# A change to a kernel

A Trainium2 kernel in Tile. Each change is traced through the code before it is run; then its result is given, and at the end why.

## The inputs

From the reference program:

~~~python
D_MODEL = 2048
BATCH = 1
SEQ = 256
DEPTH = 1
HEAD_DIM = 128
N_GDN_HEADS = 8
N_MOBA_HEADS = 8
GDN_WIDTH = N_GDN_HEADS * HEAD_DIM
MOBA_WIDTH = N_MOBA_HEADS * HEAD_DIM
MIX_WIDTH = GDN_WIDTH + MOBA_WIDTH
IN_PROJ_WIDTH = 4 * GDN_WIDTH + 2 * N_GDN_HEADS + 3 * MOBA_WIDTH
GDN_CONV = 4
GDN_CHUNK = 64
MOBA_BLOCK = 256
MOBA_TOPK = 3
MOBA_Q_CHUNK = 64
REL_BUCKETS = 32
REL_MAX_DIST = 128
MEM_LEN = 256
N_XATTN_HEADS = 4
XATTN_WIDTH = N_XATTN_HEADS * HEAD_DIM
D_FF = 5632
FFN_CONV = 3
EPS = 1e-6
NEG = -1e30
kernel_name = "hybrid_gdn_moba_parallel_heads"
_drawn_inputs = setup_inputs
def setup_inputs(seed: int = 0) -> dict:
    key = jax.random.key(seed)
    ks = jax.random.split(key, 24)
    f32 = jnp.float32
    L = DEPTH
    def nrm(k, shape, scale):
        return jax.random.normal(k, shape, f32) * scale
    def gain(k, shape):
        return 1.0 + 0.02 * jax.random.normal(k, shape, f32)
    dt = jnp.exp(jax.random.uniform(ks[6], (L, N_GDN_HEADS), f32, math.log(1e-3), math.log(1e-1)))
    return {
        "x": nrm(ks[0], (BATCH, SEQ, D_MODEL), 1.0),
        "mem": nrm(ks[1], (BATCH, MEM_LEN, D_MODEL), 1.0),
        "mix_norm_g": gain(ks[2], (L, D_MODEL)),
        "w_in": nrm(ks[3], (L, D_MODEL, IN_PROJ_WIDTH), D_MODEL ** -0.5),
        "gdn_conv_w": nrm(ks[4], (L, GDN_CONV, 3 * GDN_WIDTH), GDN_CONV ** -0.5),
        "gdn_a_log": jnp.log(jax.random.uniform(ks[5], (L, N_GDN_HEADS), f32, 1.0, 16.0)),
        "gdn_dt_bias": dt + jnp.log(-jnp.expm1(-dt)),
        "gdn_norm_g": gain(ks[7], (L, HEAD_DIM)),
        "moba_norm_g": gain(ks[8], (L, HEAD_DIM)),
        "rel_bias": nrm(ks[9], (REL_BUCKETS, N_MOBA_HEADS), 0.5),
        "w_out": nrm(ks[10], (L, MIX_WIDTH, D_MODEL), MIX_WIDTH ** -0.5),
        "xattn_norm_g": gain(ks[11], (L, D_MODEL)),
        "mem_norm_g": gain(ks[12], (L, D_MODEL)),
        "w_xq": nrm(ks[13], (L, D_MODEL, XATTN_WIDTH), D_MODEL ** -0.5),
        "w_xkv": nrm(ks[14], (L, D_MODEL, 2 * XATTN_WIDTH), D_MODEL ** -0.5),
        "w_xo": nrm(ks[15], (L, XATTN_WIDTH, D_MODEL), XATTN_WIDTH ** -0.5),
        "ffn_norm_g": gain(ks[16], (L, D_MODEL)),
        "w_gate": nrm(ks[17], (L, D_MODEL, D_FF), D_MODEL ** -0.5),
        "w_up": nrm(ks[18], (L, D_MODEL, D_FF), D_MODEL ** -0.5),
        "ffn_conv_w": nrm(ks[19], (L, FFN_CONV, D_FF), FFN_CONV ** -0.5),
        "ffn_conv_b": nrm(ks[20], (L, D_FF), 0.02),
        "w_down": nrm(ks[21], (L, D_FF, D_MODEL), D_FF ** -0.5),
        "final_norm_g": gain(ks[22], (D_MODEL,)),
    }
def setup_inputs(seed=0):
    import zlib
    import numpy as np
    out = dict(_drawn_inputs(seed))
    spreads = {}
    factors = {'gdn_norm_g': 7.919,
     'moba_norm_g': 4.496,
     'xattn_norm_g': 8.0,
     'mem_norm_g': 8.0,
     'ffn_norm_g': 4.76,
     'ffn_conv_b': 6.715,
     'final_norm_g': 2.829}
    for name, (base, spread) in spreads.items():
        noise = np.random.default_rng([zlib.crc32(name.encode()), seed]).standard_normal(out[name].shape)
        drawn = base * np.exp(spread * noise) if base else spread * noise
        out[name] = __import__('jax').numpy.asarray(drawn.astype(out[name].dtype))
    for name, factor in factors.items():
        out[name] = (out[name] * factor).astype(out[name].dtype)
    return out
~~~

## The kernel

This version passes the check below. Parts that the changes do not touch are left out, as marked.

~~~python
import math
from contextlib import ExitStack
import numpy as np
import concourse.bass as bass
import concourse.tile as tile
from concourse import mybir
from concourse._compat import with_exitstack
F32 = mybir.dt.float32
F32R = mybir.dt.float32r
AF = mybir.ActivationFunctionType
OP = mybir.AluOpType
AX = mybir.AxisListType
P = 128
S = 256
D = 2048
KT = D // P
H = 8
XH = 4
FB = 44
HB = FB // 2
NB = D // 512
EPS = 1e-6
NEG = -1e30
SCALE = 128 ** -0.5
REL_MAX = 128
ZW = (400, 384, 256)
ZH = ((0, 3), (3, 6), (6, 8))
G_MIX, G_MEM, G_X, G_F = 0, 16, 32, 48
G_GDN, G_MOBA, C_GDN, C_FFN, B_FFN = 64, 65, 66, 66 + 96, 66 + 96 + 132
SMALL = B_FFN + FB
K_ID, K_TRI, K_NEG, K_M32, K_REV, K_X = 0, 128, 256, 384, 512, 640
CONST = 1152
TW = 260
SEM, MARGIN, BACKLOG = 0.2, 0.25, 4.0
class Plan:
    def __init__(self):
        self.t = {"pe": 0.0, "act": 0.0, "dve": 0.0, "pool": 0.0, "dma": 0.0}
        self.cur, self.table = None, None
    @property
    def now(self):
        return self.t["pe"]
    def op(self, eng, cost):
        c, start = self.cur, self.t[eng]
        if c is not None:
            start = max(start, c.end + (SEM if c.eng != eng else 0.0))
        self.t[eng] = start + cost
        if c is not None:
            c.end, c.eng = start + cost, eng
    def dma(self, size):
        c, start = self.cur, max(self.t["dma"], self.now)
        if c is not None:
            start = max(start, c.end + SEM)
        self.t["dma"] = start + 0.25 + size / 380e3
        if c is not None:
            c.end, c.eng = self.t["dma"] + 2.2, "dma"
        return self.t["dma"] + 2.2
    def wait(self, t):
        self.t["pe"] = max(self.t["pe"], t)
class Engine:
    def __init__(self, plan, name, eng):
        self.plan, self.name, self.eng = plan, name, eng
    def __getattr__(self, fn):
        f = getattr(self.eng, fn)
        def call(o, *a, **k):
            n = 1
            for d in o.shape[1:]:
                n *= d
            r = f(o, *a, **k)
            if fn == "dma_start":
                self.due = self.plan.dma(4 * n * o.shape[0])
            else:
                self.plan.op(self.name, self.cost(fn, n, a))
            return r
        return call
    def cost(self, fn, n, a):
        if self.name == "pe":
            if fn == "transpose":
                return 0.11
            return n / 2400 + 0.002 if a[0].dtype == F32R else max(0.215, n / 600)
        if self.name == "act":
            if a[1] in (AF.Silu, AF.Exp) and a[1] != self.plan.table:
                self.plan.table = a[1]
                return 1.5 + n / 1200
            return 0.12 + n / 1200
        if self.name == "pool":
            return 0.15 + n / 400
        fast = fn in ("tensor_copy", "tensor_scalar")
        return 0.07 + n / (1500 if fast else 950)
class Slots:
    def __init__(self, plan, tiles, spare=0):
        self.plan, self.spare = plan, spare
        self.free = [[0.0, t] for t in tiles]
    def pop(self, spare=0):
        ok = [f for f in self.free if f[0] <= self.plan.now]
        if len(ok) <= spare:
            return None
        f = min(ok, key=lambda f: f[0])
        self.free.remove(f)
        return f[1]
    def get(self):
        t = self.pop(self.spare)
        while t is None:
            yield
            t = self.pop(self.spare)
        return t
    def put(self, t):
        c = self.plan.cur
        self.free.append([(c.end if c is not None else self.plan.now) + SEM, t])
class Job:
    def __init__(self, gen, end):
        self.gen, self.end, self.eng = gen, end, None
class Jobs:
    def __init__(self, plan):
        self.plan, self.jobs = plan, []
    def add(self, gen, wait=0.0):
        self.jobs.append(Job(gen, self.plan.now + wait))
    def tick(self):
        p = self.plan
        for j in list(self.jobs):
            if p.now < j.end + MARGIN or max(p.t["act"], p.t["dve"]) > p.now + BACKLOG:
                continue
            was, p.cur = p.cur, j
            try:
                next(j.gen)
            except StopIteration:
                self.jobs.remove(j)
            p.cur = was
    def idle(self):
        self.plan.t["pe"] += 0.2
        self.tick()
        assert self.plan.now < 5000, "jobs wait for each other"
    def drain(self):
        while self.jobs:
            self.idle()
class Unit:
    def __init__(self, n, ticks, after=None):
        self.n, self.ticks, self.after = n, ticks, after
@with_exitstack
def layer_kernel(ctx: ExitStack, tc: tile.TileContext, ins, out):
    nc = tc.nc
    p0 = ctx.enter_context(tc.tile_pool(name="p0", bufs=1))
    psum = ctx.enter_context(tc.tile_pool(name="ps", bufs=1, space=bass.MemoryType.PSUM))
    dram = ctx.enter_context(tc.tile_pool(name="dr", bufs=1, space=bass.MemoryType.DRAM))
    pm_stack = ExitStack()
    pm = pm_stack.enter_context(tc.tile_pool(name="pm", bufs=1))
    ctx.enter_context(tc.manual_schedule())
    plan = Plan()
    act, vec, pool, pe, sp = (Engine(plan, n, e) for n, e in (
        ("act", nc.scalar), ("dve", nc.vector), ("pool", nc.gpsimd), ("pe", nc.tensor), ("sp", nc.sync)))
    def mm(o, l, r, start=True, stop=True):
        pe.matmul(o, l, r, start=start, stop=stop)
    def stt(o, a, s, b, op0, op1, **kw):
        vec.scalar_tensor_tensor(o, a, s, b, op0=op0, op1=op1, **kw)
    cst = p0.tile([P, 512], F32, name="cst")
    ident, tri, negm, m32 = (cst[:, i:i + P] for i in (K_ID, K_TRI, K_NEG, K_M32))
    sml = p0.tile([P, SMALL], F32, name="sml")
    ones = p0.tile([P, P], F32, name="ones")
    pw = p0.tile([P, 8], F32, name="pw")
    NRAW, NRING, LA = 3, 4, 3
    raw = [p0.tile([P, 2048], F32, name=f"raw{i}") for i in range(NRAW)]
    hi = [p0.tile([P, 1024], F32R, name=f"hi{i}") for i in range(NRING)]
    lo = [p0.tile([P, 1024], F32R, name=f"lo{i}") for i in range(NRING)]
    xT = p0.tile([P, KT, 512], F32R, name="xT")
    T = Slots(plan, [p0.tile([P, 256], F32, name=f"t{i}") for i in range(14)])
    PADS = Slots(plan, [p0.tile([P, TW], F32, name=f"pad{i}") for i in range(3)])
    stats = p0.tile([P, 640], F32, name="stats")
    T5 = Slots(plan, [p0.tile([P, 512], F32, name=f"tt{i}") for i in range(4)])
    banks = [psum.tile([P, 512], F32, name=f"bank{i}") for i in range(8)]
    acc = Slots(plan, banks)
    aux = Slots(plan, [], spare=2)
    aux.free = acc.free
    jobs = Jobs(plan)
    def now(slots):
        t = slots.pop()
        while t is None:
            jobs.idle()
            t = slots.pop()
        return t
    _n = [0]
    def stat(w, tag=None):
        _n[0] += w
        assert _n[0] <= 640
        return stats[:, _n[0] - w:_n[0]]
    units, pairs = [], []
    def pair(ap, us):
        for k, u in enumerate(us):
            u.pair, u.off = len(pairs), sum(v.n for v in us[:k])
            units.append(u)
        pairs.append((ap, us))
    state = {"dma": 0, "prep": 0}
    def load_pair():
        i = state["dma"]
        if i < len(pairs):
            ap, us = pairs[i]
            n = sum(u.n for u in us)
            sp.dma_start(raw[i % NRAW][:, :n], ap)
            state[i] = sp.due
            state["dma"] = i + 1
    def prep():
# ... lines 200 to 207 left out
        vec.tensor_tensor(l, src, h.bitcast(F32), op=OP.subtract)
# ... lines 209 to 226 left out
    def w_units(src, k0, k1, box, evac):
        def tick(ks):
            def f(u):
                if ks[0] == k0:
                    if k0 == 0:
                        box["ps"] = now(acc)
                ps = box["ps"]
                for k in ks:
                    a = u.hi[:, (k - k0) * P:(k - k0 + 1) * P]
                    b = u.lo[:, (k - k0) * P:(k - k0 + 1) * P]
                    xk = src(k)
                    mm(ps, a, xk, start=k == 0, stop=False)
                    mm(ps[:, :256], b, xk[:, :256], start=False, stop=k == KT - 1)
            return f
        ks = list(range(k0, k1))
        return Unit((k1 - k0) * P, [tick(ks[i:i + 2]) for i in range(0, len(ks), 2)],
                    after=(lambda: evac(box["ps"])) if k1 == KT else None)
    def w_block(src, evac):
        box = {}
        return [w_units(src, 0, 8, box, evac), w_units(src, 8, 16, box, evac)]
    def s_unit(src, ks, cols, box, first, last, evac):
        def tick(k):
            def f(u):
                if first and k == ks[0]:
                    box["ps"] = [now(acc), now(acc)]
                i = ks.index(k)
                a, b = u.hi[:, i * cols:(i + 1) * cols], u.lo[:, i * cols:(i + 1) * cols]
                xs = src(k)
                for tb in range(2):
                    ps = box["ps"][tb][:, :cols]
                    xh, xl = xs[:, tb * P:(tb + 1) * P], xs[:, 256 + tb * P:256 + (tb + 1) * P]
                    mm(ps, xh, a, start=first and i == 0, stop=False)
                    mm(ps, xl, a, start=False, stop=False)
                    mm(ps, xh, b, start=False, stop=last and i == len(ks) - 1)
            return f
        return Unit(len(ks) * cols, [tick(k) for k in ks],
                    after=(lambda: evac(box["ps"])) if last else None)
    def s_block(src, kts, cols, evac):
        box = {}
        g = [kts[i:i + 2] for i in range(0, len(kts), 2)]
        return [s_unit(src, k, cols, box, k is g[0], k is g[-1], evac) for k in g]
    def rstd_of(ss, n, w, tag=None):
        r = stat(w, tag)
        vec.tensor_scalar(r, ss, 1.0 / n, EPS, op0=OP.mult, op1=OP.add)
        pool.tensor_tensor(r, r, pw[:, :w], op=OP.pow)
        return r
    def split(dst, ps, g=None):
        h, l = dst[:, :256], dst[:, 256:]
        if g is None:
            act.activation(h, ps, AF.Copy)
            vec.tensor_tensor(l, ps, h.bitcast(F32), op=OP.subtract)
        else:
            act.activation(h, ps, AF.Copy, scale=g)
            stt(l, ps, g, h.bitcast(F32), OP.mult, OP.subtract)
    def gcol(base, k):
        return sml[:, base + k:base + k + 1]
    xr = pm.tile([P, 2, D], F32, tag="C", name="xr")
    xin = ins["x"].rearrange("(b p) d -> p b d", p=P)
    for tb in range(2):
        sp.dma_start(xr[:, tb], xin[:, tb])
    act.dma_start(cst, ins["cst"][:, :512])
    act.dma_start(sml, ins["small"])
    alb = stat(16, "alb")
    pool.dma_start(alb, bass.AP(tensor=ins["alb"].tensor, offset=ins["alb"].offset, ap=[[0, P], [1, 16]]))
    relb = p0.tile([33, 8], F32, name="relb")
    hot_t, rev_t = T5.pop(), T.pop()
    hot, rev = hot_t[:33, :384], rev_t[:, :P]
    pool.dma_start(rev, ins["cst"][:, K_REV:K_REV + P])
# ... lines 295 to 300 left out
    AB = pm.tile([P, H, 1024], F32, tag="AB", name="AB")
    ED = p0.tile([P, 4096], F32, tag="E", name="ED")
    mv = ED[:, :2048].rearrange("p (b c) -> p b c", b=2)
    BT = ED[:, 2048:].rearrange("p (h c) -> p h c", h=H)
    def Dt(h):
        return AB[:, h, :512]
    def Lt(h):
        return AB[:, h, 512:]
    box = {}
    beta = [stat(2, f"beta{h}") for h in range(H)]
    gst = [stat(20, f"gst{h}") for h in range(H)]
    done = {"L": 0, "Q": 0, "U": 0, "T": False, "bt": False, "oT": 0, "oTm": 0, "d": 0, "mk": 0}
    def when(key, ap):
        while key not in box:
            jobs.idle()
        return ap()
    def xs(ver):
        return lambda k: when((ver, k), lambda: xT[:, k, :])
    def z_evac(n):
        def f(ps):
            h0, h1 = ZH[n]
            c0 = 16 if n == 0 else 0
            if n == 0:
                ba = stat(32, "ba")
                box["ba"] = ba
                for tb in range(2):
                    vec.tensor_copy(ba[:, tb * 16:(tb + 1) * 16], ps[tb][:, :16])
            for tb in range(2):
                act.activation(AB[:, h0:h1, tb * 512 + 384:tb * 512 + 512],
                               ps[tb][:, c0:c0 + (h1 - h0) * P].rearrange("p (h c) -> p h c", c=P), AF.Silu)
            yield
            for p_ in ps:
                acc.put(p_)
            if n == 0:
                jobs.add(decay_job())
        return f
    def decay_job():
        ba = box["ba"].rearrange("p (b c) -> p b c", b=2)
        w = [stat(16, f"sp{i}") for i in range(6)]
        v = [t.rearrange("p (b c) -> p b c", b=2) for t in w]
        bt8 = stat(16, "beta")
        b3 = bt8.rearrange("p (b c) -> p b c", b=2)
        nea = stat(8, "nea")
        act.activation(b3, ba[:, :, :8], AF.Exp, scale=-1.0)
        act.activation(nea, alb[:, :8], AF.Exp)
        vec.tensor_tensor(v[0], ba[:, :, 8:], alb[:, None, 8:].to_broadcast([P, 2, 8]), op=OP.add)
        stt(v[1], v[0], -1.0, v[0], OP.mult, OP.max)
        yield
        act.activation(w[1], w[1], AF.Exp, scale=-1.0)
        vec.tensor_scalar(bt8, bt8, 1.0, None, op0=OP.add)
        vec.reciprocal(bt8, bt8)
# ... lines 352 to 354 left out
        vec.tensor_scalar(w[2], w[1], 2.0, None, op0=OP.add)
        vec.reciprocal(w[2], w[2])
        vec.tensor_tensor(w[2], w[1], w[2], op=OP.mult)
        vec.tensor_tensor(w[3], w[2], w[2], op=OP.mult)
        vec.tensor_scalar(w[4], w[3], 1.0 / 17, None, op0=OP.mult)
        for c in (15, 13, 11, 9, 7, 5, 3):
            stt(w[4], w[4], 1.0 / c, w[3], OP.add, OP.mult)
        stt(w[4], w[4], 1.0, w[2], OP.add, OP.mult)
        vec.tensor_scalar(w[0], w[0], 0.0, None, op0=OP.max)
        stt(w[4], w[4], 2.0, w[0], OP.mult, OP.add)
        stt(v[5], v[4], -1.0, nea[:, None, :].to_broadcast([P, 2, 8]), OP.mult, OP.mult)
        g = v[5]
        yield
        ps = yield from aux.get()
        mm(ps[:, :16], tri, w[5])
        yield
        G = stat(16, "G")
        vec.tensor_scalar(G, ps[:, :16], -1.0, None, op0=OP.mult)
        aux.put(ps)
        for h in range(H):
            ps = yield from aux.get()
            for tb in range(2):
                mm(ps[:, tb * P:(tb + 1) * P], g[:, tb, h:h + 1].to_broadcast([P, P]), tri)
            yield
            d = Dt(h)
            stt(d[:, :P], ps[:, :P], G[:, h:h + 1], negm, OP.add, OP.add)
            stt(d[:, 256:384], ps[:, P:256], G[:, 8 + h:9 + h], negm, OP.add, OP.add)
            b21 = stat(1, f"b21_{h}")
            vec.tensor_tensor(b21, ps[:, P - 1:P], G[:, h:h + 1], op=OP.add)
            act.activation(d[:, P:256], ps[:, P:256], AF.Exp, bias=b21)
            dd = d.rearrange("p (a c) -> p a c", a=2)[:, :, :P]
            act.activation(dd, dd, AF.Exp)
            yield
            aux.put(ps)
            done["d"] = h + 1
    def bias_job():
        ps = yield from aux.get()
        mm(ps[:8, :384], relb, hot)
        yield
        rows = hot_t[:8, :384]
        vec.tensor_copy(rows, ps[:8, :384])
        aux.put(ps)
        yield
        scr = dram.tile([8, 384], F32, name="brow")
        pool.dma_start(scr, rows)
        s = scr[:, :]
        pool.dma_start(BT, bass.AP(tensor=s.tensor, offset=s.offset, ap=[[1, P], [384, 8], [1, 256]]))
        yield
        for h in range(0, H, 2):
            b = BT[:, h:h + 2, :].rearrange("p h c -> p (h c)")
            ps = yield from aux.get()
            mm(ps, rev, b)
            yield
            vec.tensor_copy(b, ps)
            yield
            aux.put(ps)
        T5.put(hot_t)
        T.put(rev_t)
        done["bt"] = True
    def conv_front(ps, blk, taps, dst_fn):
        t1 = yield from T.get()
        pad = yield from PADS.get()
        act.activation(t1[:, :256], ps[:, 256:], AF.Copy)
        pool.memset(pad[:, :3], 0.0)
        vec.tensor_tensor(pad[:, 3:259], ps[:, :256], t1[:, :256], op=OP.add)
        yield
        acc.put(ps)
        w = sml[:, C_GDN + blk * 4:C_GDN + blk * 4 + 4]
        a = t1[:, :256]
        vec.tensor_scalar(a, pad[:, 3:259], w[:, 3:4], None, op0=OP.mult)
        for j in (2, 1, 0):
            stt(a, pad[:, j:j + 256], w[:, j:j + 1], a, OP.mult, OP.add)
        PADS.put(pad)
        yield
        dst = dst_fn()
        act.activation(dst, a, AF.Silu)
        return t1, dst
    def k_evac(h):
        def f(ps):
            if "kt" not in box:
                c = pm.tile([P, 4096], F32, tag="C", name="kt")
                box["kt"] = c[:, :2048].rearrange("p (h c) -> p h c", h=H)
                box["Tb"] = c[:, 2048:].rearrange("p (m c) -> p m c", m=2 * H)
                box["U"] = pm.tile([P, 2 * H, P], F32, tag="U", name="U")
                box["sub"] = pm.tile([P, 4096], F32, tag="M", name="sub")
                pool.dma_start(box["sub"][:, 1024:1536], ins["cst"][:, K_X:K_X + 512])
                box["scr"] = dram.tile([H, P, 384], F32, name="lscr")
                pool.memset(c[:, 2048:], 0.0)
            st = gst[h]
            t1, kT = yield from conv_front(ps, h, 4, lambda: box["kt"][:, h, :])
            act.activation(t1[:, :256], kT, AF.Square)
            yield
            while done["d"] <= h:
                yield
            ps = yield from aux.get()
            for tb in range(2):
                mm(ps[:, 384 + tb:385 + tb], t1[:, tb * P:(tb + 1) * P], ones[:, :1])
            mm(ps[:, :256], kT[:, :P], kT)
            mm(ps[:, 256:384], kT[:, P:], kT[:, P:])
            yield
            T.put(t1)
            vec.tensor_scalar(st[:, 0:2], ps[:, 384:386], EPS, None, op0=OP.add)
            vec.reciprocal(st[:, 2:4], st[:, 0:2])
            vec.tensor_tensor(st[:, 2:4], st[:, 2:4], beta[h], op=OP.mult)
            pool.tensor_tensor(st[:, 6:8], st[:, 0:2], pw[:, 4:6], op=OP.pow)
            d, l = Dt(h), Lt(h)
            stt(l[:, :256], ps[:, :256], st[:, 2:3], d[:, :256], OP.mult, OP.mult)
            stt(l[:, 256:384], ps[:, 256:384], st[:, 3:4], d[:, 256:384], OP.mult, OP.mult)
            yield
            aux.put(ps)
            pool.dma_start(box["scr"][h], l[:, :384])
            done["L"] += 1
            box["L", h] = True
            if done["L"] == H:
                jobs.add(subst_job())
        return f
    def subst_job():
        sub = box["sub"]
        L = sub[:, :1024].rearrange("p (j i) -> p j i", i=32)
        X = sub[:, 1024:1536].rearrange("p (i c) -> p i c", c=16)
        W = sub[:, 1536:2048].rearrange("p (i c) -> p i c", c=16)
        s = box["scr"][:, :, :]
        for half in range(2):
            for q in range(4):
                for tb in range(2):
                    p_ = half * 64 + q * 16 + tb * 8
                    sp.dma_start(sub[p_:p_ + 8, :1024],
                                      bass.AP(tensor=s.tensor, offset=s.offset + tb * 256 + q * (32 * 384 + 32),
                                              ap=[[P * 384, 8], [384, 32], [1, 32]]))
        yield
        for r in range(31):
            n = 31 - r
            vec.tensor_tensor(W[:, :n], X[:, r:r + 1, :].to_broadcast([P, n, 16]),
                              L[:, r, r + 1:, None].to_broadcast([P, n, 16]), op=OP.mult)
            vec.tensor_tensor(X[:, r + 1:], X[:, r + 1:], W[:, :n], op=OP.subtract)
            yield
        scr = dram.tile([P, 512], F32, name="xscr")
        sp.dma_start(scr, sub[:, 1024:1536])
        s = scr[:, :]
        Tb, U = box["Tb"], box["U"]
        for half in range(2):
            for q in range(4):
                sp.dma_start(Tb[q * 32:(q + 1) * 32, :, q * 32 + half * 16:q * 32 + half * 16 + 16],
                                  bass.AP(tensor=s.tensor, offset=s.offset + (half * 64 + q * 16) * 512,
                                          ap=[[16, 32], [512, 16], [1, 16]]))
        yield
        for g in range(2):
            for tb in range(2):
                m = slice(tb * H + g * 4, tb * H + g * 4 + 4)
                vec.transpose(U[:, m, :].rearrange("p m c -> p (m c)"), Tb[:, m, :].rearrange("p m c -> p (m c)"))
                yield
            for h in range(g * 4, g * 4 + 4):
                jobs.add(u_job(h))
                yield
    def u_job(h):
        Tb, U, l = box["Tb"], box["U"], Lt(h)
        t = yield from T.get()
        off = t[:, :256].rearrange("p (b c) -> p b c", b=2)
        lv = l.rearrange("p (b c) -> p b c", b=2)[:, :, :P]
        pool.tensor_tensor(off, lv, m32[:, None, :].to_broadcast([P, 2, P]), op=OP.mult)
        yield
        ps = yield from aux.get()
        for tb in range(2):
# ... lines 518 to 521 left out
        for tb in range(2):
# ... lines 523 to 527 left out
        T.put(t)
        done["U"] += 1
    def q_evac(h):
        def f(ps):
            st = gst[h]
            qT = yield from T.get()
            t1, _ = yield from conv_front(ps, 8 + h, 4, lambda: qT[:, :256])
            act.activation(t1[:, :256], qT[:, :256], AF.Square)
            yield
            while ("L", h) not in box:
                yield
            kT = box["kt"][:, h, :]
            ps = yield from aux.get()
            for tb in range(2):
                mm(ps[:, 384 + tb:385 + tb], t1[:, tb * P:(tb + 1) * P], ones[:, :1])
            mm(ps[:, :256], kT[:, :P], qT[:, :256])
            mm(ps[:, 256:384], kT[:, P:], qT[:, P:256])
            yield
            T.put(t1)
            T.put(qT)
            vec.tensor_scalar(st[:, 10:12], ps[:, 384:386], EPS, None, op0=OP.add)
            pool.tensor_tensor(st[:, 12:14], st[:, 10:12], pw[:, 0:2], op=OP.pow)
            d = Dt(h)
            stt(d[:, :256], ps[:, :256], st[:, 2:3], d[:, :256], OP.mult, OP.mult)
            stt(d[:, 256:384], ps[:, 256:384], st[:, 3:4], d[:, 256:384], OP.mult, OP.mult)
            yield
            aux.put(ps)
            done["Q"] += 1
        return f
    def out_norm(ps, st, c_in, f_of, sink, g, z=None):
        t = yield from T.get()
        for tb in range(2):
# ... lines 560 to 564 left out
        for tb in range(2):
            o = t[:, tb * P:(tb + 1) * P]
            if z is None:
                vec.tensor_scalar(o, ps[:, tb * P:(tb + 1) * P], f[:, tb:tb + 1], None, op0=OP.mult)
            else:
                stt(o, ps[:, tb * P:(tb + 1) * P], f[:, tb:tb + 1], z[tb], OP.mult, OP.mult)
        yield
        for tb in range(2):
            pe.transpose(ps[:, 256 + tb * P:256 + (tb + 1) * P], t[:, tb * P:(tb + 1) * P], ident)
        yield
        split(sink(), ps[:, 256:], g)
        yield
        aux.put(ps)
        T.put(t)
    def v_evac(h):
        def f(ps):
            st = gst[h]
            v = yield from T.get()
            t1, vT = yield from conv_front(ps, 16 + h, 4, lambda: v[:, :256])
            yield
            ps = yield from aux.get()
            for tb in range(2):
                pe.transpose(ps[:, tb * P:(tb + 1) * P], v[:, tb * P:(tb + 1) * P], ident)
            yield
            for tb in range(2):
                act.activation(v[:, tb * P:(tb + 1) * P], ps[:, tb * P:(tb + 1) * P], AF.Copy,
                               scale=st[:, 6 + tb:7 + tb])
            yield
            aux.put(ps)
            y = t1
            while done["U"] < H or done["Q"] < H:
                yield
            l, d, U = Lt(h), Dt(h), box["U"]
            for tb in range(2):
                c = slice(tb * P, (tb + 1) * P)
                lc = tb * 256
                u = U[:, tb * H + h, :]
                ps = yield from aux.get()
                if tb == 1:
                    mm(ps[:, 384:], l[:, P:256], y[:, :P])
                    yield
                    vec.tensor_tensor(v[:, c], v[:, c], ps[:, 384:], op=OP.subtract)
                    yield
                mm(ps[:, :P], u, v[:, c])
                yield
                act.activation(y[:64, c], ps[:64, :P], AF.Copy)
                yield
                mm(ps[64:, P:256], l[:64, lc + 64:lc + P], y[:64, c])
                yield
                vec.tensor_tensor(v[64:, c], v[64:, c], ps[64:, P:256], op=OP.subtract)
                yield
                mm(ps[64:, 256:384], u[64:, 64:], v[64:, c])
                yield
                act.activation(y[64:, c], ps[64:, 256:384], AF.Copy)
                yield
                aux.put(ps)
            T.put(v)
            ps = yield from aux.get()
            mm(ps[:, :P], d[:, :P], y[:, :P])
            mm(ps[:, P:256], d[:, P:256], y[:, :P], stop=False)
            mm(ps[:, P:256], d[:, 256:384], y[:, P:256], start=False)
            yield
            T.put(t1)
            def f_of():
                a, b, r = st[:, 14:16], st[:, 16:18], st[:, 12:14]
                vec.tensor_scalar(r, r, SCALE, None, op0=OP.mult)
                vec.tensor_tensor(b, r, r, op=OP.mult)
                stt(b, b, 1.0 / P, a, OP.mult, OP.mult)
                vec.tensor_scalar(b, b, EPS, None, op0=OP.add)
                pool.tensor_tensor(b, b, pw[:, :2], op=OP.pow)
                pool.tensor_tensor(st[:, 18:20], b, r, op=OP.mult)
                return st[:, 18:20]
            def sink():
                if "oTg" not in box:
                    box["oTg"] = pm.tile([P, H, 512], F32R, tag="C", name="oTg")
                return box["oTg"][:, h, :]
            yield from out_norm(ps, st, 14, f_of, sink, gcol(G_GDN, 0), [d[:, 384:], l[:, 384:512]])
            done["oT"] += 1
            box["o", h] = True
        return f
    def plain_evac(ps):
        t = yield from T.get()
        act.activation(t[:, :256], ps[:, 256:], AF.Copy)
        vec.tensor_tensor(t[:, :256], ps[:, :256], t[:, :256], op=OP.add)
        yield
        acc.put(ps)
        return t
    def mv_evac(n):
        def f(ps):
            for tb in range(2):
                act.activation(mv[:, tb, n * 512:(n + 1) * 512], ps[tb], AF.Copy)
            yield
            for p_ in ps:
                acc.put(p_)
        return f
    def qb_evac(h):
        def f(ps):
            box["qb", h] = yield from plain_evac(ps)
        return f
    def kb_evac(h):
        def f(ps):
            kt = yield from plain_evac(ps)
            yield
            while ("qb", h) not in box or not done["bt"]:
                yield
            qt = box["qb", h]
            st = stat(16, f"mst{h}")
            ps = yield from aux.get()
            mm(ps[:, :P], qt[:, :P], kt[:, :P])
            mm(ps[:, P:384], qt[:, P:256], kt[:, :256])
            yield
            T.put(qt)
            T.put(kt)
            lg = yield from T5.get()
            stt(lg[:, :P], ps[:, :P], SCALE, BT[:, h, P:], OP.mult, OP.add)
            stt(lg[:, P:384], ps[:, P:384], SCALE, BT[:, h, :], OP.mult, OP.add)
            vec.reduce_max(st[:, 0:1], lg[:, :P], axis=AX.X)
            vec.reduce_max(st[:, 1:2], lg[:, P:384], axis=AX.X)
            vec.tensor_scalar(st[:, 0:2], st[:, 0:2], -1.0, None, op0=OP.mult)
            yield
            act.activation(lg[:, :P], lg[:, :P], AF.Exp, bias=st[:, 0:1], accum_out=st[:, 2:3])
            act.activation(lg[:, P:384], lg[:, P:384], AF.Exp, bias=st[:, 1:2], accum_out=st[:, 3:4])
            yield
            for i in range(3):
                pe.transpose(ps[:, i * P:(i + 1) * P], lg[:, i * P:(i + 1) * P], ident)
            yield
            vec.tensor_copy(lg[:, :384], ps[:, :384])
            aux.put(ps)
            yield
            ps = yield from aux.get()
            c = slice(h * P, (h + 1) * P)
            mm(ps[:, :P], lg[:, :P], mv[:, 0, c])
            mm(ps[:, P:256], lg[:, P:256], mv[:, 0, c], stop=False)
            mm(ps[:, P:256], lg[:, 256:384], mv[:, 1, c], start=False)
            yield
            T5.put(lg)
            def f_of():
                a, b, r = st[:, 4:6], st[:, 6:8], st[:, 8:10]
                vec.reciprocal(r, st[:, 2:4])
                vec.tensor_tensor(b, r, r, op=OP.mult)
                stt(b, b, 1.0 / P, a, OP.mult, OP.mult)
                vec.tensor_scalar(b, b, EPS, None, op0=OP.add)
                pool.tensor_tensor(b, b, pw[:, :2], op=OP.pow)
                pool.tensor_tensor(b, b, r, op=OP.mult)
                return b
            def sink():
                if "oTm" not in box:
                    box["oTm"] = pm.tile([P, H, 512], F32R, tag="M", name="oTm")
                return box["oTm"][:, h, :]
            yield from out_norm(ps, st, 4, f_of, sink, gcol(G_MOBA, 0))
            done["oTm"] += 1
            box["o", H + h] = True
        return f
    def resid_evac(n, name, gbase):
        def f(ps):
            while "x" not in box:
                yield
            x = box["x"]
            c = slice(n * 512, (n + 1) * 512)
            ss = box[name]
            for tb in range(2):
                vec.tensor_tensor(x[:, tb, c], ps[tb], x[:, tb, c], op=OP.add)
            yield
            for p_ in ps:
                acc.put(p_)
            for kk in range(2):
                ps = yield from aux.get()
                for k2 in range(2):
                    k = n * 4 + kk * 2 + k2
                    for tb in range(2):
                        pe.transpose(ps[:, k2 * 256 + tb * P:k2 * 256 + (tb + 1) * P],
                                     x[:, tb, k * P:(k + 1) * P], ident)
                yield
                for k2 in range(2):
                    k = n * 4 + kk * 2 + k2
                    split(xT[:, k, :], ps[:, k2 * 256:(k2 + 1) * 256], gcol(gbase, k))
                    box[2 if name == "ss2" else 3, k] = True
                aux.put(ps)
            for tb in range(2):
                t = yield from T5.get()
                act.activation(t, x[:, tb, c], AF.Square, accum_out=ss[:, tb * 4 + n:tb * 4 + n + 1])
                T5.put(t)
            box[name, "n"] = box.get((name, "n"), 0) + 1
        return f
    def rstd_rows(name):
        r = stat(2, name + "r")
        vec.reduce_sum(r, box[name].rearrange("p (b n) -> p b n", b=2), axis=AX.X)
        return rstd_of(r, D, 2, name + "s")
    def mem_job():
        while done["oT"] < H:
            yield
        mT = pm.tile([P, KT, 512], F32R, tag="AB", name="mT")
        for tb in range(2):
            m = pm.tile([P, D], F32, tag="U", name=f"mr{tb}")
            sp.dma_start(m, ins["mem"][tb * P:(tb + 1) * P])
            yield
            ss = stat(1, f"mss{tb}")
            st4 = stat(4, f"mst4{tb}")
            for n in range(4):
# ... lines 764 to 788 left out
    def mk_evac(h):
        def f(ps):
            if "kv" not in box:
                box["kv"] = pm.tile([P, 2048], F32, tag="U", name="kv")
            kT = box["kv"][:, h * 256:(h + 1) * 256]
            act.activation(kT, ps[:, 256:], AF.Copy)
            vec.tensor_tensor(kT, ps[:, :256], kT, op=OP.add)
            yield
            acc.put(ps)
            box["mk", h] = True
        return f
    def mvx_evac(ps):
        v = box["kv"][:, 1024:].rearrange("p (b c) -> p b c", b=2)
        for tb in range(2):
            act.activation(v[:, tb], ps[tb], AF.Copy)
        yield
        for p_ in ps:
            acc.put(p_)
        done["mv"] = True
    def xq_evac(h):
        def f(ps):
            qT = yield from plain_evac(ps)
            yield
            while ("mk", h) not in box or "sx" not in box:
                yield
            kT = box["kv"][:, h * 256:(h + 1) * 256]
            st = stat(16, f"xst{h}")
            ps = yield from aux.get()
            for tb in range(2):
                mm(ps[:, tb * 256:(tb + 1) * 256], qT[:, tb * P:(tb + 1) * P], kT)
            yield
            T.put(qT)
            sx = box["sx"]
            p3 = ps.rearrange("p (b c) -> p b c", b=2)
            vec.reduce_max(st[:, 0:2], p3, axis=AX.X)
            stt(st[:, 2:4], st[:, 0:2], -1.0, sx, OP.mult, OP.mult)
            yield
            pr = yield from T5.get()
            for tb in range(2):
                c = slice(tb * 256, (tb + 1) * 256)
                act.activation(pr[:, c], ps[:, c], AF.Exp, bias=st[:, 2 + tb:3 + tb], scale=sx[:, tb:tb + 1],
                               accum_out=st[:, 4 + tb:5 + tb])
            yield
            vec.reciprocal(st[:, 6:8], st[:, 4:6])
            for tb in range(2):
                c = slice(tb * 256, (tb + 1) * 256)
                vec.tensor_scalar(pr[:, c], pr[:, c], st[:, 6 + tb:7 + tb], None, op0=OP.mult)
            yield
            for mb in range(2):
                for tb in range(2):
                    pe.transpose(ps[:, mb * 256 + tb * P:mb * 256 + (tb + 1) * P],
                                 pr[:, tb * 256 + mb * P:tb * 256 + (mb + 1) * P], ident)
            yield
            vec.tensor_copy(pr[:, :256], ps[:, :256])
            act.activation(pr[:, 256:], ps[:, 256:], AF.Copy)
            aux.put(ps)
            while not done.get("mv"):
                yield
            yield
            ps = yield from aux.get()
            for mb in range(2):
                mm(ps[:, :256], box["kv"][:, 1024 + mb * 512 + h * P:1024 + mb * 512 + (h + 1) * P],
                   pr[:, mb * 256:(mb + 1) * 256], start=mb == 0, stop=mb == 1)
            yield
            T5.put(pr)
            if "oTx" not in box:
                box["oTx"] = pm.tile([P, XH, 512], F32R, tag="C", name="oTx")
            split(box["oTx"][:, h, :], ps[:, :256])
            aux.put(ps)
            box["ox", h] = True
        return f
    def gate_evac(j):
        def f(ps):
            t = yield from plain_evac(ps)
            pad = yield from PADS.get()
            pool.memset(pad[:, :2], 0.0)
            while "row" not in box:
                yield
            vec.tensor_tensor(pad[:, 2:258], t[:, :256], box["row"], op=OP.mult)
            w = sml[:, C_FFN + j * 3:C_FFN + j * 3 + 3]
            a = t[:, :256]
            yield
            vec.tensor_scalar(a, pad[:, 2:258], w[:, 2:3], None, op0=OP.mult)
            stt(a, pad[:, 1:257], w[:, 1:2], a, OP.mult, OP.add)
            stt(a, pad[:, :256], w[:, 0:1], a, OP.mult, OP.add)
            PADS.put(pad)
            yield
            act.activation(a, a, AF.Silu, bias=gcol(B_FFN, j))
            box["s", j] = t
        return f
    def up_evac(j):
        def f(ps):
            t = yield from plain_evac(ps)
            while "row" not in box:
                yield
            vec.tensor_tensor(t[:, :256], t[:, :256], box["row"], op=OP.mult)
            while ("s", j) not in box:
                yield
            yield
            s = box.pop(("s", j))
            vec.tensor_tensor(t[:, :256], t[:, :256], s[:, :256], op=OP.mult)
            T.put(s)
            yield
            split(box["actT"][:, j % HB, :], t[:, :256])
            yield
            T.put(t)
            box["act", j] = True
        return f
    def down_evac(n, last):
        def f(ps):
            x = box["x"]
            c = slice(n * 512, (n + 1) * 512)
            for tb in range(2):
                vec.tensor_tensor(x[:, tb, c], ps[tb], x[:, tb, c], op=OP.add)
                if last:
                    t = now(T5)
                    act.activation(t, x[:, tb, c], AF.Square,
                                   accum_out=box["ss4"][:, tb * 4 + n:tb * 4 + n + 1])
                    T5.put(t)
            yield
            for p_ in ps:
                acc.put(p_)
            if last and n < NB - 1:
                for tb in range(2):
                    vec.tensor_tensor(x[:, tb, c], x[:, tb, c], box["fg"][:, c], op=OP.mult)
                    yield
        return f
    wz, wst = ins["wz"], ins["wst"]
    zo = 0
    for n in range(3):
        us = s_block(xs(1), list(range(KT)), ZW[n], z_evac(n))
        for i in range(0, len(us), 2):
            w = us[i].n + us[i + 1].n
            pair(wz[:, zo:zo + w], us[i:i + 2])
            zo += w
    us = []
    for h in range(H):
        us += w_block(xs(1), k_evac(h))
    mvb = [s_block(xs(1), list(range(KT)), 512, mv_evac(n)) for n in range(2)]
    mvu = mvb[0] + mvb[1]
    for h in range(H):
        us += w_block(xs(1), q_evac(h)) + mvu[2 * h:2 * h + 2]
    for i in range(4):
        for h in (2 * i, 2 * i + 1):
            us += w_block(xs(1), v_evac(h))
        us += w_block(xs(1), qb_evac(i)) + w_block(xs(1), kb_evac(i))
    for h in range(4, 8):
        us += w_block(xs(1), qb_evac(h)) + w_block(xs(1), kb_evac(h))
    n_in = len(us)
    def osrc(k):
        return when(("o", k), lambda: box["oTg"][:, k, :] if k < H else box["oTm"][:, k - H, :])
    for n in (0, 2):
        b = [s_block(osrc, list(range(KT)), 512, resid_evac(n + i, "ss2", G_X)) for i in range(2)]
        us += b[0][:4] + b[1][:4] + b[0][4:] + b[1][4:] if n else \
            b[0][:6] + b[1][:6] + b[0][6:] + b[1][6:]
    n_out = len(us)
    def msrc(k):
        return when("mT", lambda: box["mT"][:, k, :])
    for h in range(XH):
        us += w_block(msrc, mk_evac(h))
    b = [w_block(xs(2), xq_evac(h)) for h in range(XH)]
    us += [b[0][0], b[1][0], b[0][1], b[1][1], *b[2], *b[3]]
    us += s_block(msrc, list(range(KT)), 512, mvx_evac)
    n_x = len(us)
    for n in (0, 2):
        b = [s_block(lambda k: when(("ox", k), lambda: box["oTx"][:, k, :]), list(range(XH)), 512, resid_evac(n + i, "ss3", G_F))
             for i in range(2)]
        us += [b[0][0], b[1][0], b[0][1], b[1][1]]
    n_xo = len(us)
    g0, u0, g1, u1 = (w_block(xs(3), e(j)) for j, e in ((0, gate_evac), (0, up_evac), (1, gate_evac), (1, up_evac)))
    us += [g0[0], u0[0], g1[0], u1[0], g0[1], u0[1], g1[1], u1[1]]
    for half in range(2):
        for j in range(half * HB, (half + 1) * HB):
            if j >= 2:
                us += w_block(xs(3), gate_evac(j)) + w_block(xs(3), up_evac(j))
        for n in range(NB):
            us += s_block(lambda k, half=half: when(("act", half * HB + k), lambda: box["actT"][:, k, :]), list(range(HB)), 512, down_evac(n, half == 1))
    n_z = len(units)
    for i in range(0, len(us), 2):
        pair(wst[i // 2], us[i:i + 2])
    for _ in range(NRAW):
        load_pair()
    ss = stat(2, "ss1")
    for n in range(4):
        c = slice(n * 512, (n + 1) * 512)
    s1 = stat(8, "ss1p")
    for n in range(4):
        c = slice(n * 512, (n + 1) * 512)
        act.activation(T5.free[0][1], xr[:, 0, c], AF.Square, accum_out=s1[:, n:n + 1])
        stt(T5.free[1][1], xr[:, 1, c], 1.0, xr[:, 1, c], OP.mult, OP.mult, accum_out=s1[:, 4 + n:5 + n])
    vec.reduce_sum(ss, s1.rearrange("p (b n) -> p b n", b=2), axis=AX.X)
    r1 = rstd_of(ss, D, 2, "rs1")
    for n in range(4):
        c = slice(n * 512, (n + 1) * 512)
        vec.tensor_scalar(xr[:, 0, c], xr[:, 0, c], r1[:, 0:1], None, op0=OP.mult)
        act.activation(xr[:, 1, c], xr[:, 1, c], AF.Copy, scale=r1[:, 1:2])
    for k in range(0, KT, 2):
        ps = now(aux)
        for k2 in range(2):
# ... lines 988 to 990 left out
        for k2 in range(2):
            split(xT[:, k + k2, :], ps[:, k2 * 256:(k2 + 1) * 256], gcol(G_MIX, k + k2))
            box[1, k + k2] = True
        aux.put(ps)
        if k in (2, 6, 10):
            prep()
    jobs.add(bias_job())
    stream(n_z + n_in)
    box["ss2"], box["ss3"], box["ss4"] = (stat(8, f"sq{i}") for i in (2, 3, 4))
    def x_job():
        while done["oTm"] < H:
            yield
        x = p0.tile([P, 2, D], F32, tag="E", name="xres")
        for tb in range(2):
            sp.dma_start(x[:, tb], xin[:, tb])
        box["x"] = x
    jobs.add(x_job())
    jobs.add(mem_job())
    stream(n_z + n_out)
    def sx_job():
        while box.get(("ss2", "n"), 0) < NB:
            yield
        sx = rstd_rows("ss2")
        vec.tensor_scalar(sx, sx, SCALE, None, op0=OP.mult)
        box["sx"] = sx
    jobs.add(sx_job())
    stream(n_z + n_x)
    stream(n_z + n_xo)
    pm_stack.close()
    pf = ctx.enter_context(tc.tile_pool(name="pf", bufs=1))
    box["actT"] = pf.tile([P, HB, 512], F32R, name="actT")
    fg = pf.tile([P, D], F32, name="fg")
    pool.dma_start(fg, bass.AP(tensor=ins["fg"].tensor, offset=ins["fg"].offset, ap=[[0, P], [1, D]]))
    box["fg"] = fg
    def row_job():
        while box.get(("ss3", "n"), 0) < NB:
            yield
        r = rstd_rows("ss3")
        yield
        t = yield from T.get()
        for tb in range(2):
            vec.tensor_scalar(t[:, tb * P:(tb + 1) * P], ident, r[:, tb:tb + 1], None, op0=OP.mult)
        yield
        ps = yield from aux.get()
# ... lines 1035 to 1039 left out
        box["row"] = row
    jobs.add(row_job())
    stream(len(units))
    jobs.drain()
    r = rstd_rows("ss4")
    x = box["x"]
    outv = out.rearrange("(b p) d -> p b d", p=P)
    c3 = slice(3 * 512, D)
    for tb in range(2):
        stt(x[:, tb, c3], x[:, tb, c3], r[:, tb:tb + 1], fg[:, c3], OP.mult, OP.mult)
        for n in range(3):
            c = slice(n * 512, (n + 1) * 512)
# ... lines 1052 to 1057 left out
def _w(w):
    n = w.shape[1] // P
    return w.reshape(2, 8, P, n, P).transpose(3, 0, 2, 1, 4).reshape(n, 2, P, 1024)
def _s(w):
    k, n = w.shape[0] // 256, w.shape[1] // 512
    return w.reshape(k, 2, P, n, 512).transpose(3, 0, 2, 1, 4).reshape(n, k, P, 1024)
def _layout(a):
    L = 0
    w = a["w_in"][L]
    wq, wk, wv, z, b, av, qb, kb, vb = np.split(
        w, [1024, 2048, 3072, 4096, 4104, 4112, 5136, 6160], axis=1)
    zc = [np.concatenate([b, av, z[:, :384]], axis=1), z[:, 384:768], z[:, 768:]]
    wz = np.concatenate([c.reshape(KT, P, c.shape[1]).transpose(1, 0, 2).reshape(P, -1) for c in zc], axis=1)
    us = []
    K, Q, V, QB, KB, VB = _w(wk), _w(wq), _w(wv), _w(qb), _w(kb), _s(vb)
    VB = VB.reshape(16, P, 1024)
# ... lines 1074 to 1080 left out
    O = _s(a["w_out"][L])
# ... lines 1082 to 1084 left out
    X = _w(a["w_xq"][L])
    us += [X[0][:1], X[1][:1], X[0][1:], X[1][1:], X[2], X[3]]
    us += [_s(kv[:, 512:])[0]]
    O = _s(a["w_xo"][L])
    for n in (0, 2):
        us += [O[n][:1], O[n + 1][:1], O[n][1:], O[n + 1][1:]]
    G, U = _w(a["w_gate"][L]), _w(a["w_up"][L])
# ... lines 1092 to 1098 left out
    us = np.concatenate(us, axis=0)
    wst = us.reshape(-1, 2, P, 1024).transpose(0, 2, 1, 3).reshape(-1, P, 2048)
# ... lines 1101 to 1136 left out
def _bucket(n):
    if n < 16:
        return n
    return min(31, 16 + int(np.float32(np.log(np.float32(n) / np.float32(16))) /
                            np.float32(math.log(8)) * np.float32(16)))
def kernel(**inputs):
    import concourse.bacc as _bacc
    from concourse.bass_utils import run_bass_kernel_spmd as _run
    arrays = {k: np.ascontiguousarray(v) for k, v in _layout({k: np.asarray(v) for k, v in inputs.items()}).items()}
    nc = _bacc.Bacc("TRN2", target_bir_lowering=False, num_devices=1)
    aps = {k: nc.dram_tensor(k, v.shape, mybir.dt.from_np(v.dtype), kind="ExternalInput").ap()
           for k, v in arrays.items()}
    out = nc.dram_tensor("out", (S, D), F32, kind="ExternalOutput").ap()
    with tile.TileContext(nc) as tc:
        layer_kernel(tc, aps, out)
    r = _run(nc, [arrays], core_ids=[0])
    return r.results[0]["out"].reshape(1, S, D)
~~~

## The check

Each version is built for the chip and then run in the instruction-level simulator with its race detector on. The run must end, and the outputs must be finite and agree with the reference within bounds. A version can fail by a data race, a semaphore race, a deadlock, NaN or inf, wrong values, a read of memory that it has not written, or a refusal by the build. The simulator fills memory that was never written with NaN and refuses most reads of bytes that still belong to an earlier tile. Tile gives a tile its slot at its first write; tiles of one tag take their slots in the order in which the code first writes them, while other ready work may be reordered; a deadlock over slots is found when the kernel is built.

## Change 1, to the kernel above

~~~diff
--- before.py
+++ after.py
@@ -31,7 +31,7 @@
 K_ID, K_TRI, K_NEG, K_M32, K_REV, K_X = 0, 128, 256, 384, 512, 640
 CONST = 1152
 TW = 260
-SEM, MARGIN, BACKLOG = 0.2, 0.25, 4.0
+SEM, MARGIN, BACKLOG = 0.2, 0.5, 4.0
 class Plan:
     def __init__(self):
         self.t = {"pe": 0.0, "act": 0.0, "dve": 0.0, "pool": 0.0, "dma": 0.0}
@@ -97,11 +97,11 @@
         f = min(ok, key=lambda f: f[0])
         self.free.remove(f)
         return f[1]
-    def get(self):
-        t = self.pop(self.spare)
+    def get(self, spare=0):
+        t = self.pop(max(spare, self.spare))
         while t is None:
             yield
-            t = self.pop(self.spare)
+            t = self.pop(max(spare, self.spare))
         return t
     def put(self, t):
         c = self.plan.cur
@@ -372,21 +372,23 @@
         vec.tensor_scalar(G, ps[:, :16], -1.0, None, op0=OP.mult)
         aux.put(ps)
         for h in range(H):
-            ps = yield from aux.get()
-            for tb in range(2):
-                mm(ps[:, tb * P:(tb + 1) * P], g[:, tb, h:h + 1].to_broadcast([P, P]), tri)
-            yield
-            d = Dt(h)
-            stt(d[:, :P], ps[:, :P], G[:, h:h + 1], negm, OP.add, OP.add)
-            stt(d[:, 256:384], ps[:, P:256], G[:, 8 + h:9 + h], negm, OP.add, OP.add)
-            b21 = stat(1, f"b21_{h}")
-            vec.tensor_tensor(b21, ps[:, P - 1:P], G[:, h:h + 1], op=OP.add)
-            act.activation(d[:, P:256], ps[:, P:256], AF.Exp, bias=b21)
-            dd = d.rearrange("p (a c) -> p a c", a=2)[:, :, :P]
-            act.activation(dd, dd, AF.Exp)
-            yield
-            aux.put(ps)
-            done["d"] = h + 1
+            jobs.add(decay_head(h, g, G))
+    def decay_head(h, g, G):
+        ps = yield from aux.get()
+        for tb in range(2):
+            mm(ps[:, tb * P:(tb + 1) * P], g[:, tb, h:h + 1].to_broadcast([P, P]), tri)
+        yield
+        d = Dt(h)
+        b21 = stat(1)
+        vec.tensor_tensor(b21, ps[:, P - 1:P], G[:, h:h + 1], op=OP.add)
+        stt(d[:, :P], ps[:, :P], G[:, h:h + 1], negm, OP.add, OP.add)
+        stt(d[:, 256:384], ps[:, P:256], G[:, 8 + h:9 + h], negm, OP.add, OP.add)
+        yield
+        act.activation(d[:, P:256], ps[:, P:256], AF.Exp, bias=b21)
+        dd = d.rearrange("p (a c) -> p a c", a=2)[:, :, :P]
+        act.activation(dd, dd, AF.Exp)
+        aux.put(ps)
+        box["d", h] = True
     def bias_job():
         ps = yield from aux.get()
         mm(ps[:8, :384], relb, hot)
@@ -444,7 +446,7 @@
             t1, kT = yield from conv_front(ps, h, 4, lambda: box["kt"][:, h, :])
             act.activation(t1[:, :256], kT, AF.Square)
             yield
-            while done["d"] <= h:
+            while ("d", h) not in box:
                 yield
             ps = yield from aux.get()
             for tb in range(2):
@@ -487,7 +489,8 @@
             vec.tensor_tensor(W[:, :n], X[:, r:r + 1, :].to_broadcast([P, n, 16]),
                               L[:, r, r + 1:, None].to_broadcast([P, n, 16]), op=OP.mult)
             vec.tensor_tensor(X[:, r + 1:], X[:, r + 1:], W[:, :n], op=OP.subtract)
-            yield
+            if r < 10 or r % 3 == 0:
+                yield
         scr = dram.tile([P, 512], F32, name="xscr")
         sp.dma_start(scr, sub[:, 1024:1536])
         s = scr[:, :]
@@ -580,7 +583,8 @@
         def f(ps):
             st = gst[h]
             v = yield from T.get()
-            t1, vT = yield from conv_front(ps, 16 + h, 4, lambda: v[:, :256])
+            t1, _ = yield from conv_front(ps, 16 + h, 4, lambda: v[:, :256])
+            T.put(t1)
             yield
             ps = yield from aux.get()
             for tb in range(2):
@@ -591,9 +595,9 @@
                                scale=st[:, 6 + tb:7 + tb])
             yield
             aux.put(ps)
-            y = t1
             while done["U"] < H or done["Q"] < H:
                 yield
+            y = yield from T.get(3)
             l, d, U = Lt(h), Dt(h), box["U"]
             for tb in range(2):
                 c = slice(tb * P, (tb + 1) * P)
@@ -624,7 +628,7 @@
             mm(ps[:, P:256], d[:, P:256], y[:, :P], stop=False)
             mm(ps[:, P:256], d[:, 256:384], y[:, P:256], start=False)
             yield
-            T.put(t1)
+            T.put(y)
             def f_of():
                 a, b, r = st[:, 14:16], st[:, 16:18], st[:, 12:14]
                 vec.tensor_scalar(r, r, SCALE, None, op0=OP.mult)
@@ -665,7 +669,7 @@
         def f(ps):
             kt = yield from plain_evac(ps)
             yield
-            while ("qb", h) not in box or not done["bt"]:
+            while ("qb", h) not in box or not done["bt"] or done["U"] < H:
                 yield
             qt = box["qb", h]
             st = stat(16, f"mst{h}")
@@ -914,16 +918,23 @@
                     yield
         return f
     wz, wst = ins["wz"], ins["wst"]
-    zo = 0
-    for n in range(3):
-        us = s_block(xs(1), list(range(KT)), ZW[n], z_evac(n))
+    def z_block(n):
+        us_ = s_block(xs(1), list(range(KT)), ZW[n], z_evac(n))
+        o = KT * sum(ZW[:n])
+        for i in range(0, len(us_), 2):
+            w = us_[i].n + us_[i + 1].n
+            pair(wz[:, o:o + w], us_[i:i + 2])
+            o += w
+    def put(us):
         for i in range(0, len(us), 2):
-            w = us[i].n + us[i + 1].n
-            pair(wz[:, zo:zo + w], us[i:i + 2])
-            zo += w
+            pair(wst[state.setdefault("w", 0)], us[i:i + 2])
+            state["w"] += 1
+    z_block(0)
+    for h in range(H):
+        put(w_block(xs(1), k_evac(h)))
+    z_block(1)
+    z_block(2)
     us = []
-    for h in range(H):
-        us += w_block(xs(1), k_evac(h))
     mvb = [s_block(xs(1), list(range(KT)), 512, mv_evac(n)) for n in range(2)]
     mvu = mvb[0] + mvb[1]
     for h in range(H):
@@ -964,8 +975,7 @@
         for n in range(NB):
             us += s_block(lambda k, half=half: when(("act", half * HB + k), lambda: box["actT"][:, k, :]), list(range(HB)), 512, down_evac(n, half == 1))
     n_z = len(units)
-    for i in range(0, len(us), 2):
-        pair(wst[i // 2], us[i:i + 2])
+    put(us)
     for _ in range(NRAW):
         load_pair()
     ss = stat(2, "ss1")
~~~

### Trace

1. The diff, hunk by hunk.
   - `MARGIN` goes from 0.25 to 0.5, which touches only the plan's job timing.
   - `Slots.get` takes a `spare` and pops with `max(spare, self.spare)`.
   - `decay_job` now adds eight `decay_head` jobs. Each uses one aux bank, `Dt(h)` in AB and one stats column, and sets `box["d", h]` in place of `done["d"]`.
   - `k_evac` waits on `("d", h)`.
   - `subst_job` yields less often.
   - `v_evac` returns `t1` early, takes `y` with `T.get(3)` later, and returns `y`.
   - `kb_evac` also waits for `done["U"] == H`.
   - `z_block` and `put` reorder the weight pairs to z0, K0..7, z1, z2, then the rest.
   - The final pairing loop becomes `put(us)`.

2. MARGIN. It appears only in `p.now < j.end + MARGIN`. It shifts which emission comes first and by itself adds no wait. Tile adds the semaphores from the emitted order of tile accesses, so the question is whether a code-level wait is missing or can lock up. The later steps test those.

3. `get`. For aux, `self.spare` is 2 and the default is 0, so max gives 2 as before. For T, PADS and T5 the default gives 0. Only `T.get(3)` differs: it needs at least four free tiles out of 14.

4. `decay_head`: who writes its inputs?
   - `g` is `v[5]`, a view of `w[5]` in stats. `stat` only moves forward, so the columns are never reused. `G` is written by `vec.tensor_scalar(G, ...)` before the `jobs.add` loop.
   - Each head calls `stat(1)`, eight columns in all, the same total as the old `stat(1, f"b21_{h}")`. The 640 total does not grow.
   - For h=0, the matmuls fill ps columns 0:128 and 128:256. DVE writes b21, d[0:128] and d[256:384]. After a yield, ACT reads ps[128:256] with b21 as bias and writes d[128:256]. `dd` then covers 0:128 and 256:384, all of it written. h=3 and h=7 use other AB rows.
   - DVE and ACT both read one bank. The Trainium skill's PSUM page says two engines on one bank and quadrant collide even when both only read. Both accesses are on the same bank tile, which Tile serializes.
   - `aux.put(ps)` follows the last ACT emission that reads ps, so the bank's next user is emitted later and depends on it.

5. `k_evac` reads `d[:, :256]` and `d[:, 256:384]`. `("d", h)` is set after both Exp instructions are emitted, so the read comes after the write in emission order. `q_evac` overwrites d only after `("L", h)`, which `k_evac` sets later still. Does any reader of `done["d"]` remain? The printed lines show only the replaced one.

6. `subst_job`. For r=0..9 each trip yields; then r=12, 15, ..., 30 yield. The last trip, r=30, has n=1 and 30 % 3 == 0. The arithmetic on X and W keeps its order, and the X DMA comes after it. A missing yield only emits up to three rounds together, still serialized by dependencies on `W` and `X`.

7. `v_evac`: may `t1` go back early? `conv_front` emits `act.activation(dst, a, AF.Silu)`, the last read of t1, before it returns. `T.put(t1)` follows, and a new user's write depends on that read. `v[:, :256]` is the result and stays held. `y` is written before it is read: tb=0 writes y[:64, 0:128] then y[64:, 0:128]; the tb=1 matmul reads y[:, :P]; tb=1 then fills columns 128:256. `T.put(y)` follows the final matmuls. No NaN source here.

8. Can `T.get(3)` lock up? At worst eight v tiles are held by waiting `v_evac` jobs. Once U and Q are done, each `kb_evac` frees qt and kt with only an aux bank, so with the stream stalled 14 - 8 = 6 tiles are free. y is granted at 6, 5 and 4 free, leaving 3. A job holding v and y takes only aux banks until it returns both, and `out_norm` asks for its tile afterwards. So the holders progress as long as aux banks come free.

9. The new `done["U"] < H` in `kb_evac`: suppose eight v plus three qb/kb pairs fill all 14 tiles before U finishes. Then `u_job` could not get its T tile. Is that reachable?
   - K0..7 take about 16 × (0.215 + 0.109) = 5.2 µs each in the plan, and all eight L blocks follow shortly after K7, about 41 µs past z0.
   - Then come z1 (about 15 µs), z2 (10 µs), and eight Q blocks with mv (about 82 µs) before V0: over 100 µs.
   - The substitution is 31 short DVE rounds, perhaps 20 µs of work plus job delays, then a DMA round trip, four transposes and `u_job`s. It ends well inside that window. Q jobs hold two tiles each but release them without needing U.
   
   The jam needs U to lag by more than the whole Q phase, so it is remote.

10. The wait also guards tag "M". `oTm` is first written in the kb sink, and `sub` is last read in `subst_job`, which must finish its reads before U can count to 8. Tag "C" (`oTg`) is written only after U and Q, past all reads of kt and Tb. `xr`'s reads are emitted before streaming starts.

11. The reorder of weights.
    - `z_block` offsets: n=0 gives 0, n=1 gives 16·400 = 6400, n=2 gives 16·784 = 12544, equal to the old running `zo`. The largest pair is 4·400 = 1600 columns, inside raw's 2048.
    - `put` on a K block makes one pair from two 1024-column units, so h=0..7 use wst[0..7], and `put(us)` continues at 8 with mvu or Q exactly as `wst[i // 2]` did. `state["w"]` cannot collide with the integer keys.
    - `n_z` is now z plus 16 K units, and `n_in` loses those 16, so `n_z + n_in` and the later stops keep their values. `stream` and `prep` are left out; the printed pairs and units stay consistent.

12. Do late z1 and z2 break AB? `z_evac` writes columns 384:512 and 896:1024 of rows 3..7. `decay_head` and `k_evac` write 0:384 and 512:896: disjoint. The gate is read in V's `out_norm`, after the Q blocks, and z1 and z2 precede Q in the stream. beta and decay need only z0, which is still first.

13. PSUM slots. Eight decay heads can want banks, but aux leaves two for `acc`, and a head never waits while holding one for anything but its own ticks. K jobs return their acc bank in `conv_front` before waiting on `("d", h)`, holding at most eight T tiles plus rev. No cycle follows.

14. Weighing: no certain fault was found. The riskiest new access is `kb_evac`'s wait on U while it holds T tiles. It is closed by the order K, z1, z2, Q before V, which finishes U early, and by `T.get(3)` leaving tiles free. The residue is schedule timing in left-out `stream`. The forecast is that the version passes.

Verdict before the run: it passes the check (chance of passing: 84 in 100).

### Result

The version passed the check.

## Why change 1 passed

A near version deadlocked:

~~~text
DeadlockException: Deadlock detected!
Tile oTm_2280 (needed by I-2281, InstActivation from kernel.py::68) is waiting for a slot of tag 'M' of pool 'pm' (bufs=1); all of that tag's slots are held by sub_711.
If the tiles on a line above must be live at the same time, raise bufs= for their tag or give some of them another tag.
  line 1151, in kernel: with tile.TileContext(nc) as tc:
~~~

From that version to this one (the hunks that bear on the fault; 3 others are left out):

~~~diff
--- before.py
+++ after.py
@@ -32,5 +32,5 @@
 CONST = 1152
 TW = 260
-SEM, MARGIN, BACKLOG = 0.2, 1.0, 4.0
+SEM, MARGIN, BACKLOG = 0.2, 0.5, 4.0
 class Plan:
     def __init__(self):
@@ -488,5 +490,6 @@
                               L[:, r, r + 1:, None].to_broadcast([P, n, 16]), op=OP.mult)
             vec.tensor_tensor(X[:, r + 1:], X[:, r + 1:], W[:, :n], op=OP.subtract)
-            yield
+            if r < 10 or r % 3 == 0:
+                yield
         scr = dram.tile([P, 512], F32, name="xscr")
         sp.dma_start(scr, sub[:, 1024:1536])
@@ -667,5 +670,5 @@
             kt = yield from plain_evac(ps)
             yield
-            while ("qb", h) not in box or not done["bt"]:
+            while ("qb", h) not in box or not done["bt"] or done["U"] < H:
                 yield
             qt = box["qb", h]
@@ -916,14 +919,21 @@
         return f
     wz, wst = ins["wz"], ins["wst"]
-    zo = 0
-    for n in range(3):
-        us = s_block(xs(1), list(range(KT)), ZW[n], z_evac(n))
+    def z_block(n):
+        us_ = s_block(xs(1), list(range(KT)), ZW[n], z_evac(n))
+        o = KT * sum(ZW[:n])
+        for i in range(0, len(us_), 2):
+            w = us_[i].n + us_[i + 1].n
+            pair(wz[:, o:o + w], us_[i:i + 2])
+            o += w
+    def put(us):
         for i in range(0, len(us), 2):
-            w = us[i].n + us[i + 1].n
-            pair(wz[:, zo:zo + w], us[i:i + 2])
-            zo += w
+            pair(wst[state.setdefault("w", 0)], us[i:i + 2])
+            state["w"] += 1
+    z_block(0)
+    for h in range(H):
+        put(w_block(xs(1), k_evac(h)))
+    z_block(1)
+    z_block(2)
     us = []
-    for h in range(H):
-        us += w_block(xs(1), k_evac(h))
     mvb = [s_block(xs(1), list(range(KT)), 512, mv_evac(n)) for n in range(2)]
     mvu = mvb[0] + mvb[1]
~~~

The place most easily broken is tag "M" of pool `pm`, with one slot. `sub` takes it first, and `oTm` takes it when the first `sink` in `kb_evac` runs. The kernel uses `tc.manual_schedule()`, so emission order matters. If the write of `oTm` is emitted before the last accesses of `sub`, and one of these is queued on its engine behind that write or behind work that needs it, the slot cannot come free.

The near version's message says this: `oTm_2280`, needed by the InstActivation I-2281, waits for tag 'M' held by `sub_711`. That activation is likely `act.activation(h, ps, AF.Copy, scale=g)` in `split`. There `kb_evac` waited only for `qb` and `bt`, so a head could reach `sink` while `subst_job` was still emitting rounds.

This version adds `or done["U"] < H`. U reaches 8 only through `u_job`, added after `sp.dma_start(scr, sub[:, 1024:1536])`, the last printed read of `sub`. So `oTm` always comes later in emission.

`MARGIN` at 0.5 instead of 1.0, 17 yields instead of 31, and K placed before z1 and z2 also bring the substitution forward, but only the wait enforces the order. The kernel before change 1 lacks the wait; the emission timing of its plan likely kept it clear. The rule over slots comes from the message.

On a chip. No chip run of this version is shown, and a pass in the simulator leaves that open.

The trace in hindsight. One argument above is false: step 14 says that `T.get(3)` helps to close the risk in `kb_evac`'s wait on U, but `v_evac` calls `T.get(3)` only after `done["U"]` has reached `H`, so it keeps no tile free for a `u_job` before that. The other steps hold. Step 10 decided it: it names `oTm` in the `kb_evac` sink, `sub` in `subst_job` and the wait on U between them, which is the pair in the near version's message. Step 14 instead ranked the T tiles held during that wait as the riskiest point; the result shows that this schedule does not jam there. Step 9's plan times recount (about 5.2 for a K block, about 83 for Q with `mv`, about 21 of DVE cost for 31 rounds), but its claim that U ends in time rested on left-out `stream` and `u_job` lines and on an estimate of job delays. The pass settles that doubt for this schedule only; other timings are not run.

To carry over. When emission order is steered by a timing plan and two tiles share a one-slot tag, check that an explicit wait in the code puts the last access of the old tile before the first write of the new one. Then check that the wait's holders do not starve the jobs it waits for.
